# A change to a kernel

A Trainium2 kernel in Tile. Each change is traced through the code before it is run; then its result is given, and at the end why.

## The inputs

From the reference program:

~~~python
D_MODEL = 2048
BATCH = 1
SEQ = 256
DEPTH = 2
MIX_WIDTH = D_MODEL
N_MIXERS = 4
GROUP_WIDTH = MIX_WIDTH // N_MIXERS
GMLP_CHUNK = 128
GMLP_GROUPS = 8
GMLP_GROUP_DIM = GROUP_WIDTH // GMLP_GROUPS
DIFF_HEAD_DIM = 64
DIFF_HEADS = GROUP_WIDTH // (2 * DIFF_HEAD_DIM)
ATTN_BLOCK = 128
DIL_HEAD_DIM = 64
DIL_HEADS = GROUP_WIDTH // DIL_HEAD_DIM
DIL_PATTERNS = ((128, 1), (512, 4), (2048, 16))
CONV_WIDTH = 31
CONV_CH = GROUP_WIDTH
D_FF = 4 * D_MODEL
N_IN_SPLITS = 10
IN_WIDTH = N_IN_SPLITS * GROUP_WIDTH
N_ALIBI_HEADS = DIFF_HEADS + DIL_HEADS
NORM_EPS = 1e-6
kernel_name = "hybrid_parallel_gmlp_diffattn_dilated_conformer"
_drawn_inputs = setup_inputs
def setup_inputs(seed: int = 0) -> dict:
    key = jax.random.key(seed)
    ks = jax.random.split(key, 20)
    L, f32 = DEPTH, jnp.float32
    nrm = lambda k, shape, scale: jax.random.normal(k, shape, f32) * scale
    gain = lambda k, shape: 1.0 + 0.1 * jax.random.normal(k, shape, f32)
    return {
        "x": jax.random.normal(ks[0], (BATCH, SEQ, D_MODEL), f32),
        "g_mix_pre": gain(ks[1], (L, D_MODEL)),
        "g_mix_post": gain(ks[2], (L, D_MODEL)),
        "w_in": nrm(ks[3], (L, D_MODEL, IN_WIDTH), D_MODEL ** -0.5),
        "gmlp_w": nrm(ks[4], (L, GMLP_GROUPS, GMLP_CHUNK, GMLP_CHUNK), GMLP_CHUNK ** -0.5),
        "gmlp_b": gain(ks[5], (L, GMLP_GROUPS, GMLP_CHUNK)),
        "diff_lam": nrm(ks[6], (L, 4, DIFF_HEAD_DIM), 0.1),
        "diff_subln": gain(ks[7], (L, 2 * DIFF_HEAD_DIM)),
        "conv_w": nrm(ks[8], (L, CONV_WIDTH, CONV_CH), CONV_WIDTH ** -0.5),
        "conv_b": nrm(ks[9], (L, CONV_CH), 0.02),
        "conv_norm": gain(ks[10], (L, CONV_CH)),
        "w_out": nrm(ks[11], (L, MIX_WIDTH, D_MODEL), MIX_WIDTH ** -0.5),
        "g_ffn_pre": gain(ks[12], (L, D_MODEL)),
        "g_ffn_post": gain(ks[13], (L, D_MODEL)),
        "w_ff1": nrm(ks[14], (L, D_MODEL, D_FF), D_MODEL ** -0.5),
        "w_ff2": nrm(ks[15], (L, D_FF, D_MODEL), D_FF ** -0.5),
    }
def setup_inputs(seed=0):
    import zlib
    import numpy as np
    out = dict(_drawn_inputs(seed))
    spreads = {}
    factors = {'conv_b': 2.862}
    for name, (base, spread) in spreads.items():
        noise = np.random.default_rng([zlib.crc32(name.encode()), seed]).standard_normal(out[name].shape)
        drawn = base * np.exp(spread * noise) if base else spread * noise
        out[name] = __import__('jax').numpy.asarray(drawn.astype(out[name].dtype))
    for name, factor in factors.items():
        out[name] = (out[name] * factor).astype(out[name].dtype)
    return out
~~~

## The kernel

This version passes the check below.

~~~python
import math
from contextlib import ExitStack
import numpy as np
import concourse.bass as bass
import concourse.tile as tile
from concourse import mybir
from concourse.masks import make_identity
from concourse._compat import with_exitstack
F32 = mybir.dt.float32
F32R = mybir.dt.float32r
BF16 = mybir.dt.bfloat16
AF = mybir.ActivationFunctionType
ALU = mybir.AluOpType
AX = mybir.AxisListType
PSUM = bass.MemoryType.PSUM
P = 128
L = 2
D = 2048
T = 256
GW = 512
FF = 8192
KD = D // P
EPS = 1e-6
TAPS = 31
PAD = TAPS - 1
HALF = 8
N_HEADS_ALL = 12
MASKED = 3.0e38
W_BUFS, H_BUFS, X_BUFS = 4, 7, 2
LAG = 1.5
D_ = 0.13
EARLY = 0.13
HELD = 1
CALM_LAG = 1.0
LEAD = 5
TURNS = ((0, 0), (0, 1), (0, 2), (1, 0), (1, 1), (1, 2), (0, 3), (1, 3))
SLOPES = 2.0 ** (-8.0 * np.arange(1, N_HEADS_ALL + 1) / N_HEADS_ALL)
DIFF_SLOPES = [float(SLOPES[j]) for j in range(0, N_HEADS_ALL, 3)]
DIL_SLOPES = [float(SLOPES[j]) for j in range(N_HEADS_ALL) if j % 3 != 0]
SCALE = 64 ** -0.5
SLOPE_PAIRS = [(s, s) for s in DIFF_SLOPES] + [tuple(DIL_SLOPES[2 * i : 2 * i + 2]) for i in range(4)]
LAM_INIT = [0.8 - 0.6 * float(np.exp(-0.3 * li)) for li in range(L)]
A_U, A_V, B_Q, B_K, B_V, C_Q, C_K, C_V, D_A, D_G = range(10)
IN_ORDER = []
for i in range(2):
    IN_ORDER += [("c", D_A, i), ("c", D_G, i)]
IN_ORDER += [("t", C_V, 0)]
for i in range(2, 4):
    IN_ORDER += [("c", D_A, i), ("c", D_G, i)]
for i in range(4):
    IN_ORDER += [("c", C_Q, i), ("c", C_K, i)]
IN_ORDER += [("t", B_V, 0)]
for i in range(4):
    IN_ORDER += [("c", B_Q, i), ("c", B_K, i)]
IN_ORDER += [("t", A_V, 0)]
IN_ORDER += [("t", A_U, 0)]
OUT_GROUPS = (2, 1, 3, 0)
PG_MIX_PRE, PG_FFN_PRE = 0, 16
P_CONV_B, P_CONV_N, P_SUBLN, P_CONV_W = 32, 36, 40, 41
NPAR = P_CONV_W + 4 * TAPS
class Paced:
    written = {}
    def __init__(self, engine, cost, lead=None):
        self.engine, self.cost, self.lead, self.t, self.table = engine, cost, lead, 0.0, None
    def __getattr__(self, name):
        f = getattr(self.engine, name)
        def call(*a, **k):
            start = max(self.t, self.lead.t) if self.lead else self.t
            for x in list(a) + list(k.values()):
                if hasattr(x, "tensor"):
                    start = max(start, self.known(x))
            if name == "activation" and a[2] not in (AF.Copy, AF.Square, self.table):
                start, self.table = start + 1.3, a[2]
            self.t = start + self.cost(name, a)
            there = self.t + (2.0 if name == "dma_start" else 0.0)
            for x in [a[0]] + ([k["accum_out"]] if "accum_out" in k else []):
                n = x.tensor.name
                self.written[n] = self.written[n, x.offset // 512] = self.written[n, x.offset, 0] = (there, self)
            return f(*a, **k)
        return call
    def known(self, x):
        n = x.tensor.name
        t, e = self.written.get((n, x.offset // 512)) or self.written.get(n, (0.0, None))
        if e is self:
            t = self.written.get((n, x.offset, 0), (0.0, None))[0] if self.lead else 0.0
        return t + 0.13
def _free(ap):
    return int(np.prod(ap.shape[1:]))
def _pe_cost(name, a):
    return _free(a[0]) * (4 if name == "matmul" and a[1].dtype == F32 else 1) / 2400 + 0.003
def _dve_cost(name, a):
    n = _free(a[1] if name in ("reduce_max", "reduce_sum", "bn_stats") else a[0])
    return ((128 if name == "scalar_tensor_tensor" else 70) + n) / 960
def _act_cost(name, a):
    return (140 + _free(a[0])) / 1200
def _dma_cost(name, a):
    return int(np.prod(a[0].shape)) * 4 / 354e3
@with_exitstack
def trunk_kernel(ctx, tc, xT, xt, wu, par, gpost, gw, gb, lam, ndist, mult, out):
    nc = tc.nc
    ctx.enter_context(tc.manual_schedule())
    const = ctx.enter_context(tc.tile_pool(name="const", bufs=1))
    big = ctx.enter_context(tc.tile_pool(name="big", bufs=1))
    wpool = ctx.enter_context(tc.tile_pool(name="wpool", bufs=W_BUFS))
    hpool = ctx.enter_context(tc.tile_pool(name="hpool", bufs=H_BUFS))
    ev = ctx.enter_context(tc.tile_pool(name="ev", bufs=2))
    st = ctx.enter_context(tc.tile_pool(name="st", bufs=1))
    tiny = ctx.enter_context(tc.tile_pool(name="tiny", bufs=2))
    pacc = ctx.enter_context(tc.tile_pool(name="pacc", bufs=4, space=PSUM))
    psc = ctx.enter_context(tc.tile_pool(name="psc", bufs=1, space=PSUM))
    ptr = ctx.enter_context(tc.tile_pool(name="ptr", bufs=1, space=PSUM))
    po = ctx.enter_context(tc.tile_pool(name="po", bufs=1, space=PSUM))
    tiny.tile([P, 8], F32, tag="even", name="even", bufs=1)
    Paced.written = {}
    G, PE = nc.gpsimd, Paced(nc.tensor, _pe_cost)
    V, S = Paced(nc.vector, _dve_cost, PE), Paced(nc.scalar, _act_cost, PE)
    Q = Paced(nc.sync, _dma_cost, V)
    prm = const.tile([P, L, NPAR], F32, name="prm")
    nc.scalar.dma_start(prm[:, 0, 0:KD], par[:, 0, 0:KD])
    X = big.tile([P, 2, D], F32, name="X")
    ones = const.tile([P, P], F32, name="ones")
    G.memset(ones, 1.0)
    warm = po.tile([P, P], F32, tag="o", name="warm")
    for _ in range(8):
        nc.tensor.matmul(warm, ones, ones, start=True, stop=True)
    epst = const.tile([P, 1], F32, name="epst")
    G.memset(epst, EPS)
    S.activation(tiny.tile([P, 1], F32, tag="pre", name="pre"), epst, AF.Copy)
    nc.gpsimd.dma_start(prm[:, 0, KD:], par[:, 0, KD:])
    nc.gpsimd.dma_start(prm[:, 1, :], par[:, 1, :])
    ndist_sb = const.tile([P, 3 * P], BF16, name="ndist_sb")
    mult_sb = const.tile([P, 3 * P], F32, name="mult_sb")
    ident = const.tile([P, P], F32, name="ident")
    make_identity(nc, ident)
    identb = const.tile([P, P], BF16, name="identb")
    G.tensor_copy(identb, ident)
    nsl = const.tile([P, 8, 2, 2], F32, name="nsl")
    qsc = const.tile([P, 8], F32, name="qsc")
    for pr in range(8):
        for j in range(2):
            s_ = SLOPE_PAIRS[pr][j]
            G.memset(nsl[:, pr, j, :], -s_)
            G.memset(qsc[64 * j : 64 * j + 64, pr : pr + 1], SCALE / s_)
    lamv = const.tile([P, L], F32, name="lamv")
    subg = const.tile([P, L], F32, name="subg")
    bt = const.tile([P, L, 8], F32, name="bt")
    def par_ap(li, c):
        return prm[:, li, c : c + 1]
    def prepare(room):
        lamt = room[:, 0:512].rearrange("p (l a d) -> p l a d", l=L, a=4)
        lp = room[:, 512:768].rearrange("p (l a d) -> p l a d", l=L, a=2)
        Q.dma_start(room[:, 0:512], lam.rearrange("l a d -> (l a d)").partition_broadcast(P))
        ndist_f = ev.tile([P, GW], F32, tag="junk", name="ndist_f", bufs=1)[:, 0 : 3 * P]
        Q.dma_start(ndist_f, ndist)
        Q.dma_start(mult_sb, mult)
        Q.dma_start(bt, gb)
        yield V, Q.t + 3.0
        V.tensor_copy(ndist_sb, ndist_f)
        V.tensor_tensor(lp, lamt[:, :, 0:4:2, :], lamt[:, :, 1:4:2, :], ALU.mult)
        ls = tiny.tile([P, L, 2], F32, tag="ls", name="ls", bufs=1)
        V.reduce_sum(ls, lp, axis=AX.X)
        yield S, V.t + D_
        le = tiny.tile([P, L, 2], F32, tag="le", name="le", bufs=1)
        S.activation(le, ls, AF.Exp)
        yield V, S.t + D_
        for li in range(L):
            V.scalar_tensor_tensor(lamv[:, li : li + 1], le[:, li, 0:1], LAM_INIT[li], le[:, li, 1:2], ALU.add, ALU.subtract)
            V.tensor_scalar(subg[:, li : li + 1], par_ap(li, P_SUBLN), 1.0 - LAM_INIT[li], None, ALU.mult)
    n_units = wu.shape[0]
    wt, wh, wl, hi_at = {}, {}, {}, {}
    state = {"dma": 0, "hi": 0, "lo": 0, "cur": 0, "calm": False, "held": False, "end": False, "extra": None, "extra_to": 0}
    pool_of = {}
    def load_one(parts=None):
        u = state["dma"]
        if u not in wt:
            wt[u] = wpool.tile([P, HALF * P], F32, tag="w", name=f"w{u}")
        c = slice(0, HALF * P) if parts is None else halves[parts]
        Q.dma_start(wt[u][:, c], wu[u][:, c])
        state["dma"] += parts != 0
    halves = [slice(j * HALF * P // 2, (j + 1) * HALF * P // 2) for j in range(2)]
    def split_part(j):
        u = state["hi"]
        if j == 0:
            wh[u], wl[u] = [hpool.tile([P, HALF * P], F32R, tag=x, name=f"{x}{u}") for x in "hl"]
            pool_of[u] = hpool
        c = halves[j]
        S.activation(wh[u][:, c], wt[u][:, c], AF.Copy)
        yield
        V.tensor_tensor(wl[u][:, c], wt[u][:, c], wh[u][:, c].bitcast(F32), ALU.subtract)
        if j == 1:
            wt.pop(u)
            hi_at[u] = S.t
            state["hi"] += 1
            state["lo"] += 1
            if state["dma"] < n_units:
                load_one()
    def split_hi():
        u = state["hi"]
        pool = room_for(u)
        h = pool.tile([P, HALF * P], F32R, tag="h", name=f"h{u}")
        l = pool.tile([P, HALF * P], F32R, tag="l", name=f"l{u}")
        pool_of[u] = pool
        S.activation(h, wt[u], AF.Copy)
        wh[u], wl[u], hi_at[u] = h, l, S.t
        state["hi"] += 1
    def split_lo():
        u = state["lo"]
        t = wt.pop(u)
        V.tensor_tensor(wl[u], t, wh[u].bitcast(F32), ALU.subtract)
        state["lo"] += 1
        if state["dma"] < n_units:
            load_one()
    def room_for(u):
        used = list(pool_of.values())
        if used.count(hpool) < H_BUFS:
            return hpool
        extra = state["extra"]
        return extra if extra and u < state["extra_to"] and used.count(extra) < X_BUFS else None
    def use(u, low=True):
        state["cur"] = max(state["cur"], u)
        while state["hi"] <= u:
            while state["hi"] not in wt:
                split_lo()
            split_hi()
        if not low:
            return
        while state["lo"] <= u:
            if state["hi"] <= state["lo"]:
                split_hi()
            split_lo()
    def done(u):
        wh.pop(u)
        wl.pop(u)
        pool_of.pop(u)
    unit = [0]
    soon, front, queue, lanes, back = [], [], [], [None, None], []
    held = [0]
    locks, freed = set(), {}
    def take(name):
        while name in locks:
            yield None, lambda: name not in locks
        locks.add(name)
        yield PE, freed.get(name, 0.0) + D_
    def give(name):
        locks.discard(name)
        freed[name] = max(V.t, S.t)
    def behind(engine):
        return engine.t - PE.t < (CALM_LAG if state["end"] else LAG)
    def may(e, now):
        engine, t = e[1:3]
        if engine is None:
            return t()
        if now is not None:
            return t <= now
        return t <= PE.t if engine is PE else t <= max(PE.t, engine.t) and behind(engine)
    def run(e):
        try:
            e[1:3] = next(e[0])
        except StopIteration:
            return False
        return True
    def entry(g):
        return [g, None, lambda: True]
    def split_next(most, now):
        lo, hi = state["lo"], state["hi"]
        if lo < hi and lo - state["cur"] <= most and not state["held"] and (now is not None or hi_at[lo] <= max(PE.t, V.t) and behind(V)):
            split_lo()
            return True
        if (hi < n_units and hi - lo < (W_BUFS if state["end"] else 2) and hi - state["cur"] <= most and room_for(hi)
                and (now is not None or S.known(wt[hi]) <= max(PE.t, S.t) and behind(S))):
            split_hi()
            return True
        return False
    def any_of(lst, now):
        for e in lst:
            if e is not None and may(e, now):
                if not run(e):
                    for x in (soon, front, back):
                        if e in x:
                            x.remove(e)
                    if e in lanes:
                        lanes[lanes.index(e)] = None
                return True
        return False
    def step(now=None):
        for j in range(2):
            if lanes[j] is None and queue:
                lanes[j] = entry(queue.pop(0)(j))
        if split_next(1, now) or any_of(soon[:2], now) or any_of(front, now) or split_next(2, now):
            return True
        if state["calm"]:
            return state["end"] and split_next(H_BUFS + X_BUFS, now)
        return any_of(lanes, now) or any_of(back[:1], now) or split_next(H_BUFS + X_BUFS, now)
    def pump():
        while step():
            pass
    def force(cond):
        now = PE.t
        while not cond():
            if not step() and not step(now):
                now += 0.2
    def later(f, n=1):
        held[0] += n
        def g():
            yield S, t
            yield from f()
            held[0] -= n
        t = PE.t + 0.2
        soon.append(entry(g()))
    def idle():
        return not (soon or front or queue or back or any(ln is not None for ln in lanes))
    def mm_c(ps, u, k, rhs, kk, t=None, parts="hl"):
        w = slice(k * P, (k + 1) * P)
        if t is None and "h" in parts:
            PE.matmul(ps, wh[u][:, w], rhs[:, kk, :], start=kk == 0, stop=False)
        elif t is not None:
            both = lambda x: x.rearrange("p (s t) -> p s t", s=2)[:, :, t * P : (t + 1) * P]
            PE.matmul(both(ps), wh[u][:, w], both(rhs[:, kk, :]), start=kk == 0 and t == 0, stop=False)
        if t != 0 and "l" in parts:
            PE.matmul(ps[:, T:], wl[u][:, w], rhs[:, kk, 0:T], start=False, stop=kk == KD - 1)
    def mm_t(ps, u, w, xhl, kk, t):
        h = xhl[:, kk, t * P : (t + 1) * P]
        l = xhl[:, kk, T + t * P : T + (t + 1) * P]
        PE.matmul(ps, h, wh[u][:, w], start=kk == 0, stop=False)
        PE.matmul(ps, h, wl[u][:, w], start=False, stop=False)
        PE.matmul(ps, l, wh[u][:, w], start=False, stop=kk == KD - 1)
    def unit_c(rhs):
        force(lambda: held[0] < 4)
        ps = pacc.tile([P, 2 * T], F32, tag="acc", name=f"acc{unit[0]}")
        units = range(unit[0], unit[0] + 2)
        unit[0] += 2
        for part in "hl":
            for half, u in enumerate(units):
                use(u, part == "l")
                for k in range(HALF):
                    if k % 2 == 0:
                        pump()
                    mm_c(ps, u, k, rhs, half * HALF + k, parts=part)
                if part == "l":
                    done(u)
        return ps
    def unit_t(xhl, have=None):
        force(lambda: held[0] < 3)
        pss = [pacc.tile([P, GW], F32, tag="acc", name=f"acct{unit[0]}_{t}") for t in range(2)]
        for e in range(8):
            u = unit[0]
            unit[0] += 1
            use(u)
            for k in range(2):
                if have is not None:
                    force(lambda: 2 * e + k in have)
                for t in range(2):
                    pump()
                    mm_t(pss[t], u, slice(k * GW, (k + 1) * GW), xhl, 2 * e + k, t)
            done(u)
        return pss
    def units_end(xhl, after):
        units = range(unit[0], unit[0] + 8)
        unit[0] += 8
        force(lambda: held[0] < 3)
        pss = [pacc.tile([P, GW], F32, tag="acc", name=f"acce{units[0]}_{t}") for t in range(2)]
        for e in range(8 + LEAD):
            for t, n in ((0, e), (1, e - LEAD)):
                if not 0 <= n < 8:
                    continue
                use(units[n])
                for k in range(2):
                    pump()
                    mm_t(pss[t], units[n], slice(k * GW, (k + 1) * GW), xhl, 2 * n + k, t)
                if t == 1:
                    done(units[n])
                if n == 7:
                    later(lambda t=t: after(pss[t], t))
    def group_c(rhs, have, order, us):
        force(lambda: held[0] < 2 and "sc" not in locks)
        locks.add("sc")
        pss = [pacc.tile([P, 2 * T], F32, tag="acc", name=f"accg{unit[0]}_{j}") for j in range(3)]
        pss.insert(0, psc.tile([P, 2, GW], F32, tag="sc", name=f"accg{unit[0]}_3")[:, 0, :])
        u0 = unit[0]
        unit[0] += 8
        def summed(j):
            u = ev.tile([P, T], F32, tag="us", name="us", bufs=4)
            yield from evac(pss[j], u)
            us.append(u)
            if j == 0:
                give("sc")
        for q, t in order:
            force(lambda: min(have[t : t + 1] if t is not None else have) > q)
            if t != 0:
                state["held"] = state["held"] and q < HELD
            use(u0 + 2 * q + 1, t != 0)
            for i in range(16):
                j, k = (i // 4, i % 4) if q == 3 or u0 == 0 else (i % 4, i // 4)
                if i % 2 == 0:
                    pump()
                args = lambda k: (pss[j], u0 + 2 * q + j // 2, (j % 2) * 4 + k, rhs, 4 * q + k, t)
                if t is None:
                    mm_c(*args(k), parts="h")
                    for n in range(4 if k == 3 else 0):
                        mm_c(*args(n), parts="l")
                else:
                    mm_c(*args(k))
                if q == 3 and k == 3:
                    later(lambda j=j: summed(j), 1 if j > 0 else 0)
            if t != 0:
                done(u0 + 2 * q)
                done(u0 + 2 * q + 1)
    def evac(ps, u):
        r = ev.tile([P, T], F32, tag="evr", name="evr", bufs=2)
        S.activation(r, ps[:, T:], AF.Copy)
        yield V, S.t + D_
        V.tensor_tensor(u, ps[:, 0:T], r, ALU.add)
        yield V, V.t
    def rsqrt(ss, n, shape, tag):
        a = tiny.tile(shape, F32, tag=tag + "a", name=tag + "a")
        V.tensor_scalar(a, ss, 1.0 / n, EPS, ALU.mult, ALU.add)
        yield S, V.t
        s = tiny.tile(shape, F32, tag=tag + "s", name=tag + "s")
        S.activation(s, ss, AF.Sqrt, bias=epst, scale=1.0 / n)
        yield V, S.t + D_
        r0 = tiny.tile(shape, F32, tag=tag + "r", name=tag + "r0")
        V.reciprocal(r0, s)
        yield V, V.t
        V.tensor_tensor(a, a, r0, ALU.mult)
        yield V, V.t
        V.scalar_tensor_tensor(a, a, -0.5, r0, ALU.mult, ALU.mult)
        yield V, V.t
        r = tiny.tile(shape, F32, tag=tag, name=tag)
        V.scalar_tensor_tensor(r, a, 1.5, r0, ALU.add, ALU.mult)
        return r
    def spread(r, tag):
        yield S, V.t + D_
        dg = ev.tile([P, 2, P], F32, tag="dg", name="dg", bufs=1)
        for t in range(2):
            S.activation(dg[:, t, :], ident, AF.Copy, scale=r[:, t : t + 1])
        yield PE, S.t + D_
        yield from take("sc")
        ps = psc.tile([P, 2, GW], F32, tag="sc", name="spread")[:, 0, 0:T]
        for t in range(2):
            PE.matmul(ps[:, t * P : (t + 1) * P], ones, dg[:, t, :], start=True, stop=True)
        yield S, PE.t + D_
        rb = st.tile([P, T], F32, tag=tag, name=tag)
        S.activation(rb, ps, AF.Copy)
        give("sc")
        return rb
    def hi_lo(dst, kk, src, scale=1.0):
        h = dst[:, kk, 0:T]
        S.activation(h, src, AF.Copy, scale=scale)
        yield V, S.t + D_
        if isinstance(scale, float):
            V.tensor_tensor(dst[:, kk, T:], src, h.bitcast(F32), ALU.subtract)
        else:
            V.scalar_tensor_tensor(dst[:, kk, T:], src, scale, h.bitcast(F32), ALU.mult, ALU.subtract)
    def x_square(t, q, sx):
        yield S, 0.0
        junk = ev.tile([P, GW], F32, tag="junk", name="junk", bufs=1)
        S.activation(junk, X[:, t, q * GW : (q + 1) * GW], AF.Square, accum_out=sx[:, t, q : q + 1])
    def x_stats(got, sx=None):
        if sx is None:
            ss = st.tile([P, T], F32, tag="ss", name="ssx")
            for k in range(KD):
                yield S, 0.0
                sq = ss if k == 0 else ev.tile([P, T], F32, tag="sq", name="sq")
                S.activation(sq, x_in[:, k, :], AF.Square)
                if k > 0:
                    yield V, S.t + D_
                    V.tensor_tensor(ss, ss, sq, ALU.add)
            yield PE, V.t + D_
            yield from take("o")
            s2 = token_sums(ss)
            yield V, PE.t + D_
            rtok = yield from rsqrt(s2, D, [P, 2], "rtok")
            give("o")
        else:
            yield V, S.t + D_
            s2 = tiny.tile([P, 2], F32, tag="s2", name="s2")
            V.reduce_sum(s2, sx, axis=AX.X)
            rtok = yield from rsqrt(s2, D, [P, 2], "rtok")
        rbx = yield from spread(rtok, "rbx")
        got += [rbx, rtok]
    def token_sums(ss):
        ps = po.tile([P, 2], F32, tag="o", name="sums")
        for t in range(2):
            PE.matmul(ps[:, t : t + 1], ss[:, t * P : (t + 1) * P], ones[:, 0:1], start=True, stop=True)
        return ps
    def x_first(xhl, have):
        for k in range(4, KD):
            yield from hi_lo(xhl, k, x_in[:, k, :], par_ap(0, PG_MIX_PRE + k))
            have[0] = have[1] = (k + 1) // 4
            yield S, 0.0
    def y_rms(t, sy, beside):
        yield V, S.t + D_
        ss, a, s, r0, r = [tiny.tile([P, 1], F32, tag=f"y{j}", name=f"y{j}") for j in range(5)]
        V.reduce_sum(ss, sy[:, t, :], axis=AX.X)
        S.activation(s, ss, AF.Sqrt, bias=epst, scale=1.0 / D)
        V.tensor_scalar(a, ss, -0.5 / D, -0.5 * EPS, ALU.mult, ALU.add)
        beside()
        V.reciprocal(r0, s)
        V.scalar_tensor_tensor(a, a, r0, r0, ALU.mult, ALU.mult)
        V.scalar_tensor_tensor(r, a, 1.5, r0, ALU.add, ALU.mult)
        return r
    def turn(t, r, sx, xhl, li, gcol, have):
        yield None, lambda: True
        if t == 0:
            state["turned"] = 0
        for q in range(4):
            n = TURNS.index((t, q))
            place = sum(e[3] < n for e in front if len(e) > 3)
            front.insert(place, entry(turn_part(t, q, n, r, sx, xhl, li, gcol, have)) + [n])
    def turn_part(t, q, n, r, sx, xhl, li, gcol, have):
        c = slice(q * GW, (q + 1) * GW)
        yield V, 0.0
        V.scalar_tensor_tensor(X[:, t, c], yt[:, t, c], r, X[:, t, c], ALU.mult, ALU.add)
        yield PE, V.t + EARLY
        name, pool = (("tr", ptr), ("o", po))[n % 2]
        yield None, lambda: state["turned"] == n
        yield from take(name)
        state["turned"] += 1
        ps = pool.tile([P, 4, P], F32, tag=name, name="turned")
        for j in range(4):
            PE.transpose(ps[:, j, :], X[:, t, q * GW + j * P : q * GW + (j + 1) * P], ident)
        yield S, PE.t + D_
        for k in range(4 * q, 4 * q + 4):
            S.activation(xhl[:, k, t * P : (t + 1) * P], ps[:, k % 4, :], AF.Copy, scale=par_ap(li, gcol + k))
            yield (S, 0.0) if k % 4 < 3 else (V, S.t + D_)
        for k in range(4 * q, 4 * q + 4):
            V.scalar_tensor_tensor(
                xhl[:, k, T + t * P : T + (t + 1) * P], ps[:, k % 4, :], par_ap(li, gcol + k),
                xhl[:, k, t * P : (t + 1) * P].bitcast(F32), ALU.mult, ALU.subtract)
        give(name)
        have[t] = q + 1
        front.append(entry(x_square(t, q, sx)))
    def finish(t, r):
        yield V, 0.0
        for n in range(4):
            c = slice(GW * n, GW * (n + 1))
            V.scalar_tensor_tensor(X[:, t, c], yt[:, t, c], r, X[:, t, c], ALU.mult, ALU.add)
            Q.dma_start(out[:, t, c], X[:, t, c])
    def y_block(ps, t, c, n, add, sy):
        y = yt[:, t, c]
        if add:
            yield V, 0.0
            V.tensor_tensor(y, ps, y, ALU.add)
            ps = y
            yield S, V.t + D_
        if sy is not None:
            junk = ev.tile([P, GW], F32, tag="junk", name="junk", bufs=1)
            S.activation(junk[:, 0 : c.stop - c.start], ps, AF.Square, accum_out=sy[:, t, n : n + 1])
            if n == 3:
                return ps
            yield V, 0.0
            V.tensor_tensor(y, ps, gpb[:, c], ALU.mult)
        elif not add:
            S.activation(y, ps, AF.Copy)
    def sublayer_end(rhs, first, add, li, gcol, n0=0):
        nonlocal xhl
        sy = tiny.tile([P, 2, 4], F32, tag="sy", name="sy", bufs=1)
        sx = tiny.tile([P, 2, 4], F32, tag="sx", name="sx", bufs=1)
        have, us = [0, 0], []
        pss = first
        for n in range(3):
            if pss is None:
                pss = unit_t(rhs)
            for t in range(2):
                later(lambda ps=pss[t], t=t, n=n: y_block(ps, t, slice(GW * n, GW * (n + 1)), n, add, sy))
            pss = None
        def last_in(ps, t):
            c = slice(3 * GW, 4 * GW)
            y = yield from y_block(ps, t, c, 3, add, sy)
            state["calm"] = state["end"] = li is not None
            state["held"] = li is not None and t == 1
            r = yield from y_rms(t, sy, lambda: V.tensor_tensor(yt[:, t, c], y, gpb[:, c], ALU.mult))
            g = finish(t, r) if li is None else turn(t, r, sx, xhl, li, gcol, have)
            front.insert(0, entry(g))
        if li is not None:
            xhl = big.tile([P, KD, 2 * T], F32R, tag="xhl", name="xhl")
        sqrt_soon()
        units_end(rhs, last_in)
        if li is None:
            force(idle)
            return None, None
        state["calm"] = True
        group_c(xhl, have, ((0, 0), (1, 0), (2, 0), (0, 1), (1, 1), (2, 1), (3, None)), us)
        state["calm"] = state["end"] = False
        return us, sx
    def sqrt_soon():
        t = tiny.tile([P, 1], F32, tag="pre", name="pre")
        S.activation(t, epst, AF.Sqrt)
    def conv_in(a, g):
        yield S, V.t + D_
        S.activation(g, g, AF.Sigmoid)
        yield V, S.t + D_
        h = mx.tile([P, PAD + T], F32, tag="ch", name="ch", bufs=4)
        G.memset(h[:, 0:PAD], 0.0)
        V.tensor_tensor(h[:, PAD:], a, g, ALU.mult)
        return h
    def conv_gen(li, parts, mhl, ready):
        acc = mx.tile([P, 4, T], F32, tag="cacc", name="cacc", bufs=1)
        for pair in range(2):
            yield None, lambda: 2 * pair + 1 in parts
            for j in range(TAPS):
                for i in (2 * pair, 2 * pair + 1):
                    yield V, 0.0
                    w = par_ap(li, P_CONV_W + i * TAPS + j)
                    if j == 0:
                        V.tensor_scalar(acc[:, i, :], parts[i][:, 0:T], w, par_ap(li, P_CONV_B + i), ALU.mult, ALU.add)
                    else:
                        V.scalar_tensor_tensor(acc[:, i, :], parts[i][:, j : j + T], w, acc[:, i, :], ALU.mult, ALU.add)
        yield S, V.t + D_
        ss = st.tile([P, T], F32, tag="ss", name="css")
        S.activation(ss, acc[:, 0, :], AF.Square)
        for i in range(1, 4):
            sq = ev.tile([P, T], F32, tag="sq", name="sq")
            S.activation(sq, acc[:, i, :], AF.Square)
            yield V, S.t + D_
            V.tensor_tensor(ss, ss, sq, ALU.add)
            yield S, 0.0
        yield PE, V.t + D_
        yield from take("o")
        pt_ = token_sums(ss)
        yield V, PE.t + D_
        r = yield from rsqrt(pt_, GW, [P, 2], "rc")
        give("o")
        rb = yield from spread(r, "crb")
        yield V, S.t + D_
        for i in range(4):
            V.tensor_tensor(acc[:, i, :], acc[:, i, :], rb, ALU.mult)
            yield V, 0.0
        for i in range(4):
            S.activation(acc[:, i, :], acc[:, i, :], AF.Silu, scale=par_ap(li, P_CONV_N + i))
            yield S, 0.0
        for i in range(4):
            yield from hi_lo(mhl, 8 + i, acc[:, i, :])
            ready.add(8 + i)
            yield S, 0.0
    COL = (slice(0, P), slice(P, 3 * P))
    def scores(pr, q, k, s2, nm):
        yield PE, V.t + D_
        yield from take("sc")
        ps = psc.tile([P, 2, GW], F32, tag="sc", name="sc")
        for j in range(2):
            PE.matmul(ps[:, j, 0 : 3 * P], identb, ndist_sb, start=True, stop=False)
        for b in range(2):
            for j in range(2):
                r = slice(64 * j, 64 * j + 64)
                PE.matmul(ps[:, j, COL[b]], q[r, b * P : (b + 1) * P], k[r, 0 : (b + 1) * P], start=False, stop=b == 1)
        scored.append(1)
        yield V, PE.t + D_
        m = tiny.tile([P, 2, 2], F32, tag=nm + "m", name="m", bufs=1)
        V.reduce_max(m[:, :, 0], ps[:, :, 0:P], axis=AX.X)
        yield V, 0.0
        V.reduce_max(m[:, :, 1], ps[:, :, P : 3 * P], axis=AX.X)
        yield V, V.t
        V.tensor_tensor(m, m, nsl[:, pr], ALU.mult)
        yield S, V.t + D_
        l = tiny.tile([P, 2, 2], F32, tag=nm + "l", name="l", bufs=1)
        for j in range(2):
            for b in range(2):
                S.activation(s2[:, j, COL[b]], ps[:, j, COL[b]], AF.Exp, bias=m[:, j, b : b + 1], scale=SLOPE_PAIRS[pr][j], accum_out=l[:, j, b : b + 1])
            yield S, 0.0
        give("sc")
        yield V, S.t + D_
        return l
    def transposed(p, nm, j=0):
        yield from take("tr")
        ps = ptr.tile([P, 3, P], F32, tag="tr", name="tr")
        for b in range(3):
            PE.transpose(ps[:, b, :], p[:, b * P : (b + 1) * P], ident)
        yield S, PE.t + D_
        pt = mx.tile([P, 3, P], F32, tag=f"{nm}pt{j}", name="pt", bufs=1)
        S.activation(pt, ps, AF.Copy)
        give("tr")
        yield PE, S.t + D_
        return pt
    def values(o, c0, pt, v, w):
        PE.matmul(o[:, 0, c0], pt[:, 0, :], v[:, 0, w], start=True, stop=True)
        PE.matmul(o[:, 1, c0], pt[:, 1, :], v[:, 0, w], start=True, stop=False)
        PE.matmul(o[:, 1, c0], pt[:, 2, :], v[:, 1, w], start=False, stop=True)
    def turned(on, mhl, kk, scale, ready):
        yield PE, S.t + D_
        yield from take("tr")
        ps = ptr.tile([P, T], F32, tag="tr", name="trd")
        for b in range(2):
            PE.transpose(ps[:, b * P : (b + 1) * P], on[:, b, :], ident)
        yield S, PE.t + D_
        yield from hi_lo(mhl, kk, ps, scale)
        give("tr")
        ready.add(kk)
    def dil_gen(lane, li, pr, q, k, v, mhl, ready):
        nm = f"n{lane}"
        p = mx.tile([P, 2, 3 * P], F32, tag=nm + "s2", name="p2", bufs=1)
        yield from scores(4 + pr, q, k, p, nm)
        l = tiny.tile([P, 2, 2], F32, tag=nm + "l2", name="l2", bufs=1)
        for j in range(2):
            for b in range(2):
                V.scalar_tensor_tensor(p[:, j, COL[b]], p[:, j, COL[b]], 1.0, mult_sb[:, COL[b]], ALU.mult, ALU.mult, accum_out=l[:, j, b : b + 1])
                yield V, 0.0
        V.reciprocal(l, l)
        yield S, V.t + D_
        for j in range(2):
            for b in range(2):
                S.activation(p[:, j, COL[b]], p[:, j, COL[b]], AF.Copy, scale=l[:, j, b : b + 1])
        yield PE, S.t + D_
        pts = []
        for j in range(2):
            pts.append((yield from transposed(p[:, j], nm, j)))
        yield from take("o")
        o = po.tile([P, T], F32, tag="o", name="od")
        for b in range(2):
            for j in range(2):
                w = slice(128 * pr + 64 * j, 128 * pr + 64 * j + 64)
                PE.matmul(o[64 * j : 64 * j + 64, b * P : T], v[:, b, w], pts[j][:, b : 2] if b == 0 else pts[j][:, 2], start=b == 0, stop=b == 1)
        yield S, PE.t + D_
        yield from hi_lo(mhl, pr, o)
        give("o")
        ready.add(pr)
    def diff_gen(lane, li, h, q, k, v, mhl, ready):
        nm = f"n{lane}"
        p = mx.tile([P, 2, 3 * P], F32, tag=nm + "s2", name="p2", bufs=1)
        l = yield from scores(h, q, k, p, nm)
        V.reciprocal(l, l)
        yield V, V.t
        V.tensor_scalar(l[:, 1], l[:, 1], lamv[:, li : li + 1], None, ALU.mult)
        yield S, V.t + D_
        for b in range(2):
            S.activation(p[:, 1, COL[b]], p[:, 1, COL[b]], AF.Copy, scale=l[:, 1, b : b + 1])
        for b in range(2):
            yield V, S.t + D_ if b == 0 else 0.0
            V.scalar_tensor_tensor(p[:, 0, COL[b]], p[:, 0, COL[b]], l[:, 0, b : b + 1], p[:, 1, COL[b]], ALU.mult, ALU.subtract)
        yield PE, V.t + D_
        pt = yield from transposed(p[:, 0], nm)
        yield from take("o")
        o = po.tile([P, 2, P], F32, tag="o", name="ob")
        values(o, slice(0, P), pt, v, slice(h * P, (h + 1) * P))
        yield S, PE.t + D_
        ss = tiny.tile([P, 2], F32, tag=nm + "oss", name="oss", bufs=1)
        on = mx.tile([P, 2, P], F32, tag=nm + "on", name="onb", bufs=1)
        for b in range(2):
            S.activation(on[:, b, :], o[:, b, :], AF.Square, accum_out=ss[:, b : b + 1])
        yield V, S.t + D_
        rs = yield from rsqrt(ss, P, [P, 2], nm + "ors")
        yield S, V.t + D_
        for b in range(2):
            S.activation(on[:, b, :], o[:, b, :], AF.Copy, scale=rs[:, b : b + 1])
        give("o")
        yield from turned(on, mhl, 4 + h, subg[:, li : li + 1], ready)
    def gate_gen(lane, li, vn, wT, done_z):
        for c in range(2):
            yield V, S.t + D_
            s6 = tiny.tile([P, 6], F32, tag="s6", name="s6")
            V.bn_stats(s6, vn[:, c, :])
            yield V, V.t
            mv = tiny.tile([P, 2], F32, tag="mv", name="mv")
            V.bn_aggr(mv, s6)
            yield V, V.t
            rs = yield from rsqrt(mv[:, 1:2], 1, [P, 1], "vrs")
            yield V, V.t
            V.tensor_scalar(vn[:, c, :], vn[:, c, :], mv[:, 0:1], rs, ALU.subtract, ALU.mult)
        for g0 in (0, 4):
            yield PE, V.t + D_
            yield from take("o")
            z = po.tile([P, 4, 2, 64], F32, tag="o", name="z")
            for g in range(4):
                PE.matmul(z[:, g], wT[:, g0 + g, :], vn[:, :, 64 * (g0 + g) : 64 * (g0 + g) + 64], start=True, stop=True)
            yield V, PE.t + D_
            V.tensor_tensor(
                vn[:, :, 64 * g0 : 64 * g0 + 256].rearrange("p c (g d) -> p g c d", g=4), z,
                bt[:, li, g0 : g0 + 4].unsqueeze(2).unsqueeze(3).to_broadcast([P, 4, 2, 64]), ALU.add)
            give("o")
        done_z.extend(range(2))
    def gate_out(lane, u, z, done_z, mhl, ready):
        for c in range(2):
            yield None, lambda: c in done_z
            yield V, V.t
            V.tensor_tensor(u[:, c, :], u[:, c, :], z[:, c, :], ALU.mult)
            yield PE, V.t + D_
            yield from take("tr")
            ps = ptr.tile([P, 4, P], F32, tag="tr", name="tra")
            for j in range(4):
                PE.transpose(ps[:, j, :], u[:, c, j * P : (j + 1) * P], ident)
            yield S, PE.t + D_
            h, l = mhl[:, 12:16, c * P : (c + 1) * P], mhl[:, 12:16, T + c * P : T + (c + 1) * P]
            S.activation(h, ps, AF.Copy)
            yield V, S.t + D_
            V.tensor_tensor(l, ps, h.bitcast(F32), ALU.subtract)
            give("tr")
        ready.update(range(12, 16))
    def mtile(tag, bufs):
        return mx.tile([P, T], F32, tag=tag, name=tag, bufs=bufs)
    x_in = big.tile([P, KD, T], F32, tag="mhl", name="x_in")
    def load_x(a, b):
        Q.dma_start(x_in[:, a:b, :], xT[:, a:b, :])
    load_x(0, 2)
    load_one(0)
    load_x(2, 4)
    load_one(1)
    load_one(0)
    load_one(1)
    load_x(4, 8)
    load_one()
    for li in range(L):
        rx = []
        if li == 0:
            us = []
            sx = None
            xhl = big.tile([P, KD, 2 * T], F32R, tag="xhl", name="xhl")
            have = [0, 0]
            g = x_first(xhl, have)
            for u in range(2):
                for j in range(2):
                    parts = [split_part(j)]
                    if u == 0:
                        parts = [hi_lo(xhl, 2 * j + k, x_in[:, 2 * j + k, :], par_ap(0, PG_MIX_PRE + 2 * j + k)) for k in range(2)] + parts
                    for _ in range(2):
                        for p in parts:
                            next(p, None)
                if u == 0:
                    load_x(8, 12)
            have[0] = have[1] = 1
            for u in range(2, 4):
                for _ in range(4):
                    next(g)
                use(u)
                if u == 2:
                    load_x(12, 16)
                    load_one()
            front.append(entry(g))
            state["calm"] = True
            group_c(xhl, have, [(q, None) for q in range(4)], us)
            state["calm"] = False
            front.append(entry(x_stats(rx)))
        else:
            front.append(entry(x_stats(rx, sx)))
        if li > 0:
            state["extra"] = None
            ffn.close()
        mix = ExitStack()
        mx = mix.enter_context(tc.tile_pool(name=f"mx{li}", bufs=2, reuse_waits="tile"))
        parts, chans, vtok, scored, started, ready, done_z = {}, {}, {}, [], 0, set(), []
        if li == 0:
            room = mx.tile([P, 4 * T], F32, tag="cacc", name="room", bufs=1)
            back.append(entry(prepare(room)))
        def chan_in(grp, i, c, ps=None):
            if ps is not None:
                c = mtile("dag", 3) if grp in (D_A, D_G) else mtile("qk", 4)
                yield from evac(ps, c)
            else:
                yield V, 0.0
            if grp in (B_Q, C_Q):
                pr = i + (4 if grp == C_Q else 0)
                V.scalar_tensor_tensor(c, c, qsc[:, pr : pr + 1], rx[0], ALU.mult, ALU.mult)
            else:
                V.tensor_tensor(c, c, rx[0], ALU.mult)
            chans[grp, i] = c
            if grp == D_G:
                parts[i] = yield from conv_in(chans[D_A, i], c)
            elif grp == C_K:
                queue.append(lambda lane: dil_gen(lane, li, i, chans[C_Q, i], c, vtok[C_V], mhl, ready))
            elif grp == B_K:
                queue.append(lambda lane: diff_gen(lane, li, i, chans[B_Q, i], c, vtok[B_V], mhl, ready))
        def tok_in(grp, pss, vs):
            for t in range(2):
                yield S, 0.0
                S.activation(vs[:, t, :], pss[t], AF.Gelu_apprx_tanh if grp in (A_V, A_U) else AF.Copy, scale=rx[1][:, t : t + 1])
            if grp == A_V:
                queue.append(lambda lane: gate_gen(lane, li, vs, wT, done_z))
            elif grp == A_U:
                queue.append(lambda lane: gate_out(lane, vs, vtok[A_V], done_z, mhl, ready))
        for n, (kind, grp, i) in enumerate(IN_ORDER[4:]):
            if kind == "t":
                pss = unit_t(xhl)
                if n == 0:
                    force(lambda: rx)
                    mhl = big.tile([P, KD, 2 * T], F32R, tag="mhl", name=f"mhl{li}")
                    back.append(entry(conv_gen(li, parts, mhl, ready)))
                    if li == 0:
                        for t in range(2):
                            Q.dma_start(X[:, t, :], xt[:, t, :])
                if grp == A_U:
                    force(lambda: set(range(4)) <= ready)
                vtok[grp] = vs = mx.tile([P, 2, GW], F32, tag="g4", name="vt", bufs=4)
                later(lambda grp=grp, pss=pss, vs=vs: tok_in(grp, pss, vs), 2)
                if grp == B_V:
                    wT = mx.tile([P, 8, P], F32, tag="g4", name="wT", bufs=4)
                    Q.dma_start(wT, gw[li])
                    G.affine_select(wT, wT, pattern=[[0, 8], [1, P]], compare_op=ALU.is_ge, fill=0.0, base=0, channel_multiplier=-1)
                if grp == C_V:
                    force(lambda: len(us) == 4)
                    for (_, g_, i_), u in zip(IN_ORDER, us):
                        later(lambda g_=g_, i_=i_, u=u: chan_in(g_, i_, u), 0)
                continue
            ps = unit_c(xhl)
            if grp in (C_Q, B_Q):
                force(lambda: started - len(scored) <= 1)
                started += 1
            later(lambda grp=grp, i=i, ps=ps: chan_in(grp, i, None, ps))
        pss = unit_t(mhl, ready)
        force(lambda: idle())
        mix.close()
        ffn = ExitStack()
        fp = ffn.enter_context(tc.tile_pool(name=f"fp{li}", bufs=1, reuse_waits="tile"))
        state["extra"] = ffn.enter_context(tc.tile_pool(name=f"hx{li}", bufs=X_BUFS, reuse_waits="tile"))
        state["extra_to"] = (li + 1) * (n_units // L) + 8
        def utile():
            return fp.tile([P, T], F32, tag="u", name="u", bufs=4)
        def gain(i):
            g = fp.tile([P, D], F32, tag="gpb", name="gpb")
            G.dma_start(g, gpost[i, li].partition_broadcast(P))
            return g
        yt = fp.tile([P, 2, D], F32, tag="yt", name="yt")
        gpb = gain(0)
        us, sx = sublayer_end(mhl, pss, False, li, PG_FFN_PRE)
        rx = []
        front.append(entry(x_stats(rx, sx)))
        yt = fp.tile([P, 2, D], F32, tag="yt", name="yt")
        gpb = gain(1)
        for blk in range(4):
            fhl = big.tile([P, KD, 2 * T], F32R, tag="mhl", name=f"f{li}_{blk}")
            ready = set()
            def f_in(u, j, ps=None, fhl=fhl, ready=ready):
                if ps is not None:
                    u = utile()
                    yield from evac(ps, u)
                else:
                    yield V, 0.0
                V.tensor_tensor(u, u, rx[0], ALU.mult)
                yield V, V.t
                V.scalar_tensor_tensor(u, u, 0.0, u, ALU.max, ALU.mult)
                yield S, V.t + D_
                yield from hi_lo(fhl, j, u)
                ready.add(j)
            j = 0
            if blk == 0:
                held_ps = [unit_c(xhl) for _ in range(2)]
                force(lambda: rx and len(us) == 4)
                for u in us:
                    later(lambda u=u, j=j: f_in(u, j), 0)
                    j += 1
                for ps in held_ps:
                    later(lambda ps=ps, j=j: f_in(None, j, ps))
                    j += 1
            while j < KD:
                ps = unit_c(xhl)
                later(lambda ps=ps, j=j: f_in(None, j, ps))
                j += 1
            pss = unit_t(fhl, ready)
            if blk == 3:
                args = (None, None) if li == L - 1 else (li + 1, PG_MIX_PRE)
                us, sx = sublayer_end(fhl, pss, True, *args)
                continue
            for n in range(4):
                if n > 0:
                    pss = unit_t(fhl)
                for t in range(2):
                    later(lambda ps=pss[t], t=t, n=n, blk=blk: y_block(ps, t, slice(GW * n, GW * (n + 1)), n, blk > 0, None))
    ffn.close()
def _pack_weights(w_in, w_out, w_ff1, w_ff2):
    parts = []
    def blocked(w):
        k, n = w.shape
        return w.reshape(k // 1024, 8, P, n // P, P).transpose(3, 0, 2, 1, 4).reshape(n // P, k // 1024, P, 1024)
    def tokens(w):
        n = w.shape[1]
        return w.reshape(-1, 1024 // n, P, n).transpose(0, 2, 1, 3).reshape(-1, P, 1024)
    def grouped(b):
        b = b.reshape(2, 2, 2, P, 2, 4 * P)
        return b.transpose(2, 4, 0, 3, 1, 5).reshape(-1, P, 1024)
    def ending(w):
        return [tokens(w[:, n * GW : (n + 1) * GW]) for n in range(4)]
    for li in range(L):
        w = w_in[li]
        first = []
        rest = []
        for kind, grp, i in IN_ORDER:
            if kind == "c":
                b = blocked(w[:, grp * GW + i * P : grp * GW + (i + 1) * P])[0]
            else:
                b = tokens(w[:, grp * GW : (grp + 1) * GW])
            (first if len(first) < 4 else rest).append(b)
        parts.append(grouped(np.stack(first)))
        parts += rest
        wo = np.concatenate([w_out[li][g * GW : (g + 1) * GW] for g in OUT_GROUPS])
        parts += ending(wo)
        f1 = blocked(w_ff1[li])
        for blk in range(4):
            b = f1[blk * KD : (blk + 1) * KD]
            if blk == 0:
                parts.append(grouped(b[:4]))
                b = b[4:]
            parts.append(b.reshape(-1, P, 1024))
            b = w_ff2[li][blk * D : (blk + 1) * D]
            parts += ending(b) if blk == 3 else [tokens(b[:, n * GW : (n + 1) * GW]) for n in range(4)]
    return np.ascontiguousarray(np.concatenate(parts))
def _shape_constants():
    r = np.arange(P)
    own = r[:, None] - r[None, :]
    d = np.stack([own, own + P, own], 1)
    dist = np.where(d >= 0, -d, -MASKED).astype(np.float32)
    mult = np.where(d >= 0, (d <= 128) * 1 + (d % 4 == 0) * 1 + (d % 16 == 0) * 1, 0).astype(np.float32)
    return dist, mult
def kernel(x, g_mix_pre, g_mix_post, w_in, gmlp_w, gmlp_b, diff_lam, diff_subln,
           conv_w, conv_b, conv_norm, w_out, g_ffn_pre, g_ffn_post, w_ff1, w_ff2):
    import concourse.bacc as _bacc
    from concourse.bass_utils import run_bass_kernel_spmd as _run
    def cols(a):
        return np.asarray(a).reshape(L, -1, P).transpose(2, 0, 1)
    f = [np.asarray(a) for a in (w_in, w_out, w_ff1, w_ff2)]
    dist, mult = _shape_constants()
    cw = np.asarray(conv_w).reshape(L, TAPS, 4, P).transpose(3, 0, 2, 1).reshape(P, L, 4 * TAPS)
    par = np.concatenate([cols(g_mix_pre), cols(g_ffn_pre),
                          cols(conv_b), cols(conv_norm), cols(diff_subln), cw], axis=2)
    arrays = {
        "xT": np.asarray(x)[0].reshape(T, KD, P).transpose(2, 1, 0),
        "xt": np.asarray(x)[0].reshape(2, P, D).transpose(1, 0, 2),
        "wu": _pack_weights(*f),
        "par": par,
        "gpost": np.stack([np.asarray(g_mix_post), np.asarray(g_ffn_post)]),
        "gw": np.asarray(gmlp_w).transpose(0, 3, 1, 2),
        "gb": np.asarray(gmlp_b).transpose(2, 0, 1),
        "lam": np.asarray(diff_lam),
        "ndist": dist.reshape(P, 3 * P),
        "mult": mult.reshape(P, 3 * P),
    }
    arrays = {f"in_{k}": np.ascontiguousarray(v) for k, v in arrays.items()}
    nc = _bacc.Bacc("TRN2", target_bir_lowering=False, num_devices=1, dynamic_dma_scratch_size=4096)
    args = [nc.dram_tensor(n, a.shape, mybir.dt.from_np(a.dtype), kind="ExternalInput").ap() for n, a in arrays.items()]
    args.append(nc.dram_tensor("out_0", (P, 2, D), F32, kind="ExternalOutput").ap())
    with tile.TileContext(nc) as tc:
        trunk_kernel(tc, *args)
    r = _run(nc, [arrays], core_ids=[0])
    y = r.results[0]["out_0"]
    return np.ascontiguousarray(y.transpose(1, 0, 2).reshape(1, T, D))
~~~

## The check

Each version is built for the chip and then run in the instruction-level simulator with its race detector on. The run must end, and the outputs must be finite and agree with the reference within bounds. A version can fail by a data race, a semaphore race, a deadlock, NaN or inf, wrong values, a read of memory that it has not written, or a refusal by the build. The simulator fills memory that was never written with NaN and refuses most reads of bytes that still belong to an earlier tile. Tile gives a tile its slot at its first write; tiles of one tag take their slots in the order in which the code first writes them, while other ready work may be reordered; a deadlock over slots is found when the kernel is built. The race detector takes semaphore waits and drains, with what follows from them, as order. Queue order serves between TensorE's matmuls and transposes, except in the row-tile case below; on another engine it does not order a compute instruction's write after an earlier compute instruction's read, whatever the distance. It also counts as data races, when nothing orders them, two engines on one PSUM bank and 32-partition quadrant, reads included; two matmuls from different row tiles of one tiling mode into one bank and quadrant; and two Pool instructions in which different Q7 cores both read or both write the same 16 partitions, the cores being counted from each operand's start partition. A wait on an engine's compute instruction covers its earlier compute instructions. Most reads of SBUF or PSUM bytes last written under another tensor's name are refused, padding included.

## Change 1, to the kernel above

~~~diff
--- before.py
+++ after.py
@@ -554,7 +554,7 @@
             S.activation(y, ps, AF.Copy)
     def sublayer_end(rhs, first, add, li, gcol, n0=0):
         nonlocal xhl
-        sy = tiny.tile([P, 2, 4], F32, tag="sy", name="sy", bufs=1)
+        sy = tiny.tile([P, 2, 5], F32, tag="sy", name="sy", bufs=1)
         sx = tiny.tile([P, 2, 4], F32, tag="sx", name="sx", bufs=1)
         have, us = [0, 0], []
         pss = first
~~~

### Trace

1. The diff has one hunk with one line. In `sublayer_end`, the `sy` tile (pool `tiny`, SBUF, tag `"sy"`, `bufs=1`, F32) goes from `[P, 2, 4]` to `[P, 2, 5]`. The row per partition goes from 8 to 10 elements, which is 32 to 40 bytes. The stride of dim 1 goes from 4 to 5 elements. No PSUM bank, tag name or explicit semaphore changes.

2. Size and allocation. The tag `"sy"` is allocated only in `sublayer_end`, so no other tile sets its slot size. The growth is 8 bytes before any rounding, too little to call for a space sum. `sx` keeps `[P, 2, 4]`. `sy[:, 1, :]` now starts at byte 20 of the row, a multiple of 4, and the Trainium skill's SBUF page asks only for a start at a multiple of the element size. This point closes on legality.

3. Writers of `sy`. The only one is in `y_block`: `S.activation(junk[:, 0 : c.stop - c.start], ps, AF.Square, accum_out=sy[:, t, n : n + 1])`. It is reached from `sublayer_end` by two routes.
   - The loop `for n in range(3)` with `for t in range(2)` calls `y_block(ps, t, ..., n, add, sy)`, giving n = 0, 1, 2.
   - `last_in` calls `y_block(ps, t, c, 3, add, sy)`, giving n = 3.
   
   With the new stride, t=0 writes elements 0, 1, 2, 3 and t=1 writes elements 5, 6, 7, 8. Elements 4 and 9 (bytes 16-19 and 36-39) are written by neither.

4. Is there another write of column 4? No `memset` of `sy` appears between its allocation and its use. The ordinary `y_block` calls in blocks 0 to 2 of the feed-forward pass `None` for `sy`, so `if sy is not None` is false there. `x_square` writes `sx[:, t, q : q + 1]`, which is another tile. The `accum_out` operand is `[P, 1]` wide and adds up one value per partition, so it cannot spill into column 4. The gap stands.

5. Readers of `sy`. In `y_rms`: `V.reduce_sum(ss, sy[:, t, :], axis=AX.X)`. The slice on the last dim is open, so it follows the shape: five elements per partition instead of four. For t=0 it reads elements 0..4, for t=1 elements 5..9. In each case the last element is one of the unwritten ones from step 3.

6. Could those bytes hold a harmless zero? The pool `tiny` is opened at the kernel's start and stays open to its end. The tag `"sy"` has its one slot, and its first user is the layer 0 mixer's `sublayer_end`. Nothing has written the slot before, so bytes 16-19 have never been written when the first `last_in` (t=0) runs. The simulator fills such memory with NaN. In later calls (layer 0 feed-forward, then layer 1) the slot's earlier tiles had the same shape and left the same two elements untouched, so there is no later rescue either.

7. Consequence if the read were let through. `ss` would be NaN in all 128 partitions. `S.activation(s, ss, AF.Sqrt, ...)` and `V.tensor_scalar(a, ss, -0.5 / D, ...)` carry it to `r`, and `turn_part` multiplies `yt` by `r` into `X[:, t, c]`. The residual would become NaN, then every later stage and `out`. The root event comes before that: the reduction's read of a never-written column.

8. Remaining places: pacing. `Paced` records `x.offset // 512` and the exact offset for `sy`. The largest free offset goes from 7 to 8, so the bucket does not move. `_dve_cost` for the `reduce_sum` counts `_free(a[1])`, 5 instead of 4, about 1 ns more. This can shift a scheduling decision slightly, but the decisions are gated by `locks`, `have` and `force` conditions that do not depend on it. No circular wait comes from it.

9. Remaining places: ordering. The reduction follows the ScalarE accumulator writes as a tracked dependency on `sy`, and Tile supplies its wait. The extra column has no producer, so there is no wait for it, but there is also no competing writer, hence no race. `sx` and its `V.reduce_sum(s2, sx, axis=AX.X)` keep four columns with q = 0..3 all written, so that reader stays sound.

10. Weighing. One fault is found and it is certain on every schedule: `V.reduce_sum(ss, sy[:, t, :], axis=AX.X)` takes in column 4, which no instruction writes. It is met first at the end of the layer 0 mixer, t=0. NaN downstream is the same fault's later effect. Build refusal, race and deadlock have no support in the steps above. The forecast is a failure by a read of never-written memory.

Verdict before the run: it reads memory that it has not written, or goes out of bounds (chance of passing: 2 in 100).

### Result

The version read memory that it had not written, or went out of bounds.

~~~text
RuntimeError: Attempt to read data for sbuf tensor sy_2938 (id: 481) accessed memory that's partially uninitialized
~~~

## Trying a fix

Step 5 found this fault: tensor `sy_2938` (id 481) in the message is a tile of tag `"sy"`, and "partially uninitialized" fits four written elements of five. The reduction must name the four written columns; the tile keeps its width of 5.

~~~diff
--- before.py
+++ after.py
@@ -492,5 +492,5 @@
         yield V, S.t + D_
         ss, a, s, r0, r = [tiny.tile([P, 1], F32, tag=f"y{j}", name=f"y{j}") for j in range(5)]
-        V.reduce_sum(ss, sy[:, t, :], axis=AX.X)
+        V.reduce_sum(ss, sy[:, t, 0:4], axis=AX.X)
         S.activation(s, ss, AF.Sqrt, bias=epst, scale=1.0 / D)
         V.tensor_scalar(a, ss, -0.5 / D, -0.5 * EPS, ALU.mult, ALU.add)
~~~

Columns 0 to 3 are all written by `y_block` with n = 0..3 before `y_rms` runs, so the bounded read touches only written bytes and sums the same four partial squares as the passing version. `_dve_cost` counts 4 again, so the pacing returns to that version's. The wider row already came through the build. The fifth column has no other reader, so little risk remains. Chance of passing: 97 in 100.

The patched version passed the check.

The run confirms that the bounded slice cures the fault: the reduction now takes the four written columns, and the check passed, with outputs inside the bounds (the patched version was not run on a chip). It adds no order and gives up no overlap. The width of 5 stays, with its fifth column neither written nor read. The printed code shows no other reader of `sy` to mend.

## Why change 1 failed

The deciding rule is the check's own: the simulator fills memory that was never written with NaN, and a read of it can fail the version, as this reduction's read does. Before the change the width of 4 matched the four values of n, so the open slice covered exactly what `y_block` wrote.

The fault is there on a chip too (not run): the code adds a word with no producer into the sum of squares that sets the scale `r`, so the result depends on whatever SBUF held, and is right only if that word happens to be zero or negligible.

The trace in hindsight. The forecast before the first run was right. Step 5 decided it, by setting the open slice against the columns counted in step 3; both hold. The message confirms the partly unwritten read of `sy`. That the first read is t=0 of the layer 0 mixer stays likely, since the message names no row. The NaN spread of step 7 was not seen, because the read was refused first. Step 8 leaves out that `may` and `split_next` also compare the engines' times, which the extra 1 ns can move; the refused read does not turn on that. The patched version passed with the reduction bounded and the wider tile kept, which bears out that the open slice, not the width by itself, was the fault.

To carry over. When a tile grows, count the elements its writers fill and compare them with every slice that reads it, above all the open ones, which grow with the shape.
